# A change to a kernel

A Trainium2 kernel in Tile for eight cores. Each change is traced through the code before it is run; then its result is given, and at the end why.

## The inputs

From the reference program:

~~~python
D_MODEL = 2048
BATCH = 1
SEQ = 256
DEPTH = 2
N_EVEN = (DEPTH + 1) // 2
N_ODD = DEPTH // 2
RMS_EPS = 1e-6
HG_HEADS = 8
HG_KDIM = 128
HG_VDIM = D_MODEL // 2 // HG_HEADS
HG_CHUNK = 64
HG_K_TOTAL = HG_HEADS * HG_KDIM
HG_V_TOTAL = HG_HEADS * HG_VDIM
SB_HEADS = 8
SB_HEAD_DIM = D_MODEL // 2 // SB_HEADS
SB_BLOCK = 128
SB_TOTAL = SB_HEADS * SB_HEAD_DIM
AB_SIZES = (HG_K_TOTAL, HG_K_TOTAL, HG_V_TOTAL, HG_V_TOTAL, SB_TOTAL, SB_TOTAL, SB_TOTAL)
AB_IN_DIM = sum(AB_SIZES)
AB_SPLITS = tuple(int(v) for v in np.cumsum(AB_SIZES)[:-1])
MIX_WIDTH = HG_V_TOTAL + SB_TOTAL
POOL_WINDOWS = (2, 4, 8, 16)
N_POOL_GROUPS = len(POOL_WINDOWS)
POOL_GROUP = D_MODEL // N_POOL_GROUPS
FFN_HIDDEN = -(-8 * D_MODEL // (3 * 256)) * 256
kernel_name = 'hgrn2_stickbreak_pool_hybrid'
_drawn_inputs = setup_float32
def setup_float32(seed: int = 0) -> dict:
    key = jax.random.key(0)
    ks = jax.random.split(key, 14)
    f32 = jnp.float32
    nrm = lambda k, shape, fan_in: jax.random.normal(k, shape, f32) * (fan_in ** -0.5)
    return {
        'x': jax.random.normal(ks[0], (BATCH, SEQ, D_MODEL), f32),
        'mix_norm': 1.0 + 0.02 * jax.random.normal(ks[1], (DEPTH, D_MODEL), f32),
        'ffn_norm': 1.0 + 0.02 * jax.random.normal(ks[2], (DEPTH, D_MODEL), f32),
        'final_norm': 1.0 + 0.02 * jax.random.normal(ks[3], (D_MODEL,), f32),
        'ab_w_in': nrm(ks[4], (N_EVEN, D_MODEL, AB_IN_DIM), D_MODEL),
        'lb_logits': 0.1 * jax.random.normal(ks[5], (N_EVEN + 1, HG_K_TOTAL), f32),
        'hg_out_norm': 1.0 + 0.02 * jax.random.normal(ks[6], (N_EVEN, HG_VDIM), f32),
        'ab_w_out': nrm(ks[7], (N_EVEN, MIX_WIDTH, D_MODEL), MIX_WIDTH),
        'pool_w': nrm(ks[8], (N_ODD, N_POOL_GROUPS, POOL_GROUP, POOL_GROUP), POOL_GROUP),
        'pool_scale': 1.0 + 0.02 * jax.random.normal(ks[9], (N_ODD, D_MODEL), f32),
        'ffn_w_gate': nrm(ks[10], (DEPTH, D_MODEL, FFN_HIDDEN), D_MODEL),
        'ffn_w_up': nrm(ks[11], (DEPTH, D_MODEL, FFN_HIDDEN), D_MODEL),
        'ffn_w_down': nrm(ks[12], (DEPTH, FFN_HIDDEN, D_MODEL), FFN_HIDDEN),
    }
def setup_float32(seed=0):
    import zlib
    import numpy as np
    out = dict(_drawn_inputs(seed))
    spreads = {}
    factors = {'mix_norm': 2.741,
     'ffn_norm': 3.272,
     'final_norm': 2.939,
     'lb_logits': 8.0,
     'hg_out_norm': 6.301,
     'pool_scale': 4.78}
    for name, (base, spread) in spreads.items():
        noise = np.random.default_rng([zlib.crc32(name.encode()), seed]).standard_normal(out[name].shape)
        drawn = base * np.exp(spread * noise) if base else spread * noise
        out[name] = __import__('jax').numpy.asarray(drawn.astype(out[name].dtype))
    for name, factor in factors.items():
        out[name] = (out[name] * factor).astype(out[name].dtype)
    return out
def setup_inputs():
    return {k: jnp.asarray(v).astype(jnp.bfloat16) for k, v in setup_float32(0).items()}
~~~

## The kernel

This version passes the check below.

~~~python
import numpy as np
import ml_dtypes
import concourse.bass as bass
from concourse import mybir
BF = mybir.dt.bfloat16
F32 = mybir.dt.float32
U16 = mybir.dt.uint16
ALU = mybir.AluOpType
ACT = mybir.ActivationFunctionType
AX = mybir.AxisListType
D = 2048
EPS = 1e-6
FMIN = 2.75e-5
SYNC = mybir.DependencyInfo(mybir.DependencyClass.Sync, mybir.DependencyReason.DATA)
ALL8 = ("core_a", "core_b", "hbm")
def input_shard_spec():
    return {
        "ab_w_out": (None, None, ALL8),
        "ffn_norm": (None, ALL8),
        "final_norm": (ALL8,),
        "lb_logits": (None, ALL8),
        "pool_w": (None, ("core_a", "core_b"), None, "hbm"),
        "pool_scale": (None, ALL8),
        "ffn_w_gate": (None, None, ALL8),
        "ffn_w_up": (None, None, ALL8),
        "ffn_w_down": (None, ALL8, None),
        "ab_w_in": (None, None, ALL8),
    }
def _constants():
    i = np.arange(128)
    ident = np.eye(128, dtype=np.float32)
    band = np.zeros((4, 128, 3, 128), np.float32)
    for g, w in enumerate((2, 4, 8, 16)):
        d = i[None, :] - i[:, None]
        inw = (d >= 0) & (d < w)
        band[g, :, 0] = inw / np.minimum(i + 1, w)[None, :] - ident
        band[g, :, 1] = inw / w - ident
        band[g, :, 2] = (d + 128 < w) / w
    return band[:, :, 0].copy(), band[:, :, 1:].astype(ml_dtypes.bfloat16)
def kernel(tc, ins, outs):
    nc = tc.nc
    out = outs[0]
    band0_np, band_np = _constants()
    band0_d = nc.inline_tensor(band0_np, name="band0_d")
    band_d = nc.inline_tensor(band_np, name="band_d")
    import contextlib
    with contextlib.ExitStack() as es:
        cp = es.enter_context(tc.sbuf_pool(name="cp", bufs=1))
        tp = es.enter_context(tc.sbuf_pool(name="tp", bufs=2))
        pp = es.enter_context(tc.psum_pool(name="pp", bufs=8))
        early_stack = es.enter_context(contextlib.ExitStack())
        ep = early_stack.enter_context(tc.sbuf_pool(name="ep", bufs=1))
        w = ep.tile([128, 16, 896], BF, name="w")
        at = early_stack.enter_context(tc.sbuf_pool(name="at", bufs=2))
        def ps(shape, dt=F32):
            return pp.tile(shape, dt, name="ps", tag="ps")
        GROUPS = ((0, 128), (128, 192), (192, 256))
        KS = list(range(0, 16, 2)) + list(range(1, 16, 2))
        inflight = []
        def wload(out_, in_, after=(), depth=3):
            d = nc.sync.dma_start(out=out_, in_=in_)
            for o in ([inflight[-depth]] if len(inflight) >= depth else []) + list(after):
                tc.add_manual_dep(d.ins, o.ins.name,
                                  SYNC, reason="pace")
            inflight.append(d)
        x = ins["x"][0]
        cb = cp.tile([128, 256], BF, name="cb")
        ident, negm = cb[:, 0:128], cb[:, 128:256]
        nc.gpsimd.memset(ident, 1.0)
        nc.gpsimd.affine_select(out=ident, in_=ident, compare_op=ALU.is_equal, fill=0.0, base=0, pattern=[[1, 128]], channel_multiplier=-1)
        pid_v = nc.vector.partition_id()
        pid_a = nc.scalar.partition_id()
        pid_g = nc.gpsimd.partition_id()
        xs = [ep.tile([128, D], BF, name=f"xs{h}", tag=f"xs{h}") for h in range(2)]
        for i in range(2):
            nc.sync.dma_start(out=xs[0][:, 1024 * i:1024 * i + 1024], in_=x[0:128, 1024 * i:1024 * i + 1024])
        prm = ep.tile([16, 128], BF, name="prm")
        prm2 = ep.tile([8, 128], BF, name="prm2")
        nc.scalar.dma_start(out=prm[0:16, :], in_=ins["mix_norm"][0].rearrange("(a b) -> a b", b=128))
        nc.scalar.dma_start(out=prm2[0:4, :], in_=ins["ffn_norm"].rearrange("l (a b) -> (l a) b", b=128))
        nc.scalar.dma_start(out=prm2[4:6, :], in_=ins["lb_logits"][:, :])
        nc.scalar.dma_start(out=prm2[6:7, :], in_=ins["hg_out_norm"][:, :])
        nc.scalar.preload_act_table_set("natural_log_exp_and_others")
        wv = ins["ab_w_in"][0].rearrange("(k p) n -> p k n", p=128)
        for k in (0, 2, 4, 6, 8, 10, 12, 14, 15):
            e = k + (2 if k < 14 else 1)
            nc.sync.dma_start(out=w[:, k:e, :], in_=wv[:, k:e, :])
        nc.sync.dma_start(out=xs[1][:], in_=x[128:256, :])
        cf = cp.tile([128, 2, 128], F32, name="cf")
        nc.gpsimd.memset(negm, 0.0)
        nc.gpsimd.affine_select(out=negm, in_=negm, compare_op=ALU.is_gt, fill=-1e9, base=0, pattern=[[1, 128]], channel_multiplier=-1)
        nc.gpsimd.tensor_scalar(cf[:, 0], negm, -1.0, None, op0=ALU.max)
        nc.gpsimd.memset(cf[:, 1], -1.0)
        upper, nones = (cf[:, i] for i in range(2))
        hmask = cp.tile([128, 128], U16, name="hmask")
        xo = cp.tile([128, 2, 256], BF, name="xo")
        wo = cp.tile([128, 16, 256], BF, name="wo")
        def gu_pieces(l, tiles):
            return [(tiles[k // 2][:, k % 2, i, :], ins[n][l].rearrange("(k p) n -> p k n", p=128)[:, k, :])
                    for k in KS for i, n in enumerate(("ffn_w_gate", "ffn_w_up"))]
        def load(pieces, n, after=(), depth=4):
            for _ in range(min(n, len(pieces))):
                wload(*pieces.pop(0), after, depth=depth)
        def pack_lo(gul, k):
            nc.vector.tensor_copy(gul[1][:, k], gul[0][k // 2][:, k % 2, :, 640:704])
        def load_wd(l, t):
            v = ins["ffn_w_down"][l]
            for j in range(5):
                for n in range(0, 2048, 1024):
                    wload(t[j][:, n:n + 1024], v[128 * j:128 * j + 128, n:n + 1024], depth=4 if l else 3)
            for two in range(2):
                wload(t[5][64 * two:64 * two + 64, 0:1024], v[640:704, 1024 * two:1024 * two + 1024], depth=5)
            return t
        G1 = [cp.tile([128, 8, 264], BF, name=f"G1{h}") for h in range(2)]
        G2 = [cp.tile([128, 2080], BF, name=f"G2{h}") for h in range(2)]
        G4, G5, G7 = G1, G2, G1
        RS = [cp.tile([128, 2048], BF, name=f"RS{h}") for h in range(2)]
        PR = [cp.tile([128, 8, 128], BF, name=f"PR{h}") for h in range(2)]
        shared = [t[:] for t in G1 + G2 + RS + PR]
        with tc.collective(replica_groups=[list(range(8))], shared_outs=shared, sems=26) as cc:
            sems = iter(cc.sems)
            def send(dst, src):
                s = next(sems)
                n = cc.remote_dma_broadcast_einops(dst.bitcast(F32), src.bitcast(F32), remote_sem=s, repeat="R p f -> S p R f")
                cc.wait_inc(s, n, acquire=[dst])
            def scatter(dst, src):
                s = next(sems)
                n = cc.remote_dma_broadcast_einops(dst, src, remote_sem=s, rearrange="R p S f -> S p R f")
                cc.wait_inc(s, n, acquire=[dst])
            onesb = cp.tile([128, 128], BF, name="onesb")
            nc.vector.memset(onesb[:], 1.0)
            stg = [ep.tile([128, 8, 128], BF, name=f"stg{h}") for h in range(2)]
            atts = [ep.tile([128, 128], BF, name=f"atts{h}") for h in range(2)]
            pay1 = [ep.tile([128, 256], BF, name=f"pay1{h}") for h in range(2)]
            for h in range(2):
                nc.gpsimd.memset(stg[h][:], 0.0)
                nc.gpsimd.memset(atts[h][:], 0.0)
            khats = [ep.tile([128, 8, 128], BF, name=f"khat{h}") for h in range(2)]
            for h in range(2):
                nc.gpsimd.memset(khats[h][:], 0.0)
            pf = cp.tile([128, 32], F32, name="pf")
            sc = cp.tile([128, 16], F32, name="sc")
            mx, e0, e1, sm, lb, ob, nob, xmin, epsv, mhalf = (sc[:, i:i + 1] for i in range(10))
            nc.vector.memset(epsv, EPS)
            nc.vector.memset(mhalf, -0.5)
            def params0():
                pt = ps([128, 32], BF)
                nc.tensor.transpose(pt[:, 0:16], prm[:], ident[0:16, 0:16])
                nc.vector.tensor_copy(pf[:, 0:16], pt[:, 0:16])
            def params():
                nc.vector.scalar_tensor_tensor(hmask[:], negm, 0.0, ident, op0=ALU.is_ge, op1=ALU.add)
                pt = ps([128, 32], BF)
                nc.tensor.transpose(pt[:, 0:7], prm2[0:7, :], ident[0:7, 0:7])
                nc.vector.tensor_copy(pf[:, 16:23], pt[:, 0:7])
                nc.vector.tensor_tensor(mx, pf[:, 20:21], pf[:, 21:22], op=ALU.max)
                nc.vector.tensor_scalar(mx, mx, -1.0, None, op0=ALU.mult)
                nc.scalar.activation(e0, pf[:, 20:21], ACT.Exp, bias=mx)
                nc.scalar.activation(e1, pf[:, 21:22], ACT.Exp, bias=mx)
                nc.vector.tensor_tensor(sm, e0, e1, op=ALU.add)
                nc.vector.reciprocal(sm, sm)
                nc.vector.tensor_tensor(lb, e0, sm, op=ALU.mult)
                nc.vector.tensor_tensor(ob, e1, sm, op=ALU.mult)
                nc.vector.tensor_scalar(nob, ob, -1.0, None, op0=ALU.mult)
                nc.vector.tensor_scalar(xmin, lb, -1.0, FMIN, op0=ALU.mult, op1=ALU.add)
                nc.vector.tensor_scalar(xmin, xmin, 1.8e-35, None, op0=ALU.max)
                nc.scalar.activation(xmin, xmin, ACT.Ln)
            hgn = pf[:, 22:23]
            def rstd_of(ssq, name):
                ms = tp.tile([128, 1], F32, name="ms" + name, tag="ms")
                nc.vector.tensor_scalar(ms[:], ssq, 1.0 / D, EPS, op0=ALU.mult, op1=ALU.add)
                r = cp.tile([128, 1], F32, name="rstd" + name)
                nc.gpsimd.tensor_tensor(r[:], ms[:], mhalf, op=ALU.pow)
                return r
            hT = [ep.tile([128, 16, 128], BF, name=f"hT{h}") for h in range(2)]
            def rstd_x(h):
                sq = tp.tile([128, 3], F32, name="sqx")
                junk = tp.tile([128, 1024], BF, name="junk", tag="st")
                junk2 = tp.tile([128, 1024], BF, name="junk2", tag="act")
                for i in (1, 2):
                    cols = slice(512 * i + 512, 512 * i + 1024)
                    nc.vector.scalar_tensor_tensor(junk2[:, cols.start - 1024:cols.stop - 1024], xs[h][:, cols], 1.0, xs[h][:, cols], op0=ALU.mult, op1=ALU.mult, accum_out=sq[:, i:i + 1])
                    yield
                nc.scalar.activation(junk[:], xs[h][:, 0:1024], ACT.Square, accum_out=sq[:, 0:1])
                yield
                ss = tp.tile([128, 1], F32, name="ssx")
                nc.vector.tensor_reduce(ss[:], sq[:], axis=AX.X, op=ALU.add)
                r = tp.tile([128, 1], F32, name="rx")
                nc.scalar.activation(r[:], ss[:], ACT.Ln, scale=1.0 / D, bias=epsv)
                nc.scalar.activation(r[:], r[:], ACT.Exp, scale=-0.5)
                return r
            def transpose_x(h):
                pt = {}
                for c0, c1 in ((0, 6), (6, 10), (10, 16)):
                    pt[c0] = ps([128, 8, 128], BF)
                    for c in range(c0, c1):
                        nc.tensor.transpose(pt[c0][:, c - c0, :], xs[h][:, 128 * c:128 * c + 128], ident)
                def by_dve(c0, q):
                    nc.vector.tensor_tensor(hT[h][:, q:q + 3, :], pt[c0][:, q - c0:q - c0 + 3, :],
                                            pf[:, q:q + 3].unsqueeze(2).to_broadcast([128, 3, 128]), op=ALU.mult)
                by_dve(0, 0)
                by_dve(0, 3)
                for c in range(6, 10):
                    nc.scalar.activation(hT[h][:, c, :], pt[6][:, c - 6, :], ACT.Copy, scale=pf[:, c:c + 1])
                yield
                by_dve(10, 10)
                yield
                by_dve(10, 13)
            Rx = [ep.tile([128, 1, 128], F32, name=f"Rx{h}") for h in range(2)]
            def split_diag(dg, r):
                nc.vector.tensor_scalar(dg[:, 0], ident, r[:], None, op0=ALU.mult)
                nc.vector.scalar_tensor_tensor(dg[:, 1], ident, r[:], dg[:, 0], op0=ALU.mult, op1=ALU.subtract)
            def row_sums(p, dg):
                for i in range(2):
                    nc.tensor.matmul(p[:], onesb[:], dg[:, i], start=i == 0, stop=i == 1)
            def norm_x(h):
                r = yield from rstd_x(h)
                dg = tp.tile([128, 2, 128], BF, name="dg")
                split_diag(dg, r)
                yield
                pr = ps([128, 128])
                row_sums(pr, dg)
                nc.vector.tensor_copy(Rx[h][:, 0, :], pr[:])
            def warm(n):
                p = ps([128, 512])
                for _ in range(n):
                    nc.tensor.matmul(p[:, 0:128], onesb[:], onesb[:], start=True, stop=True)
            slot_v = [nc.vector.snap((pid_v * 7 + j) % 8) for j in range(7)]
            slot_a = [nc.scalar.snap((pid_a * 7 + j) % 8) for j in range(7)]
            marks = {}
            def evac_all(h, pj):
                done = []
                for j in (0, 4, 1, 5, 2, 6, 3):
                    p = pj[j // 4][:, j % 4, :].unsqueeze(1)
                    if j >= 4:
                        d = nc.scalar.copy(stg[h][:, bass.ds(slot_a[j], 1), :], p)
                    else:
                        d = nc.vector.tensor_copy(stg[h][:, bass.ds(slot_v[j], 1), :], p)
                    for o, e in done:
                        if o != (j >= 4):
                            tc.declare_no_dep(d.ins, e.ins, reason="different slots")
                    done.append((j >= 4, d))
                marks["evac"] = done[4][1]
                return [d for _, d in done[-2:]]
            def proj(h):
                pj = [ps([128, 4, 128]) for _ in range(2)]
                for k in range(16):
                    for j in range(7):
                        nc.tensor.matmul(pj[j // 4][:, j % 4, :], w[:, k, 128 * j:128 * j + 128], hT[h][:, k, :],
                                         start=k == 0 and j % 4 == 0, stop=k == 15 and j in (3, 6), skip_group_check=True)
                        if j == 3 or j == 6:
                            yield
                done = evac_all(h, pj)
                scatter(PR[h][:], stg[h][:])
                for d in done:
                    tc.add_manual_dep(cc.triggers[-1].ins, d.ins.name, SYNC, reason="both engines' slots")
            rslot_v = {s: nc.vector.snap((pid_v + 8 * s) // 7) for s in (1, 4, 5)}
            rslot_g = {s: nc.gpsimd.snap((pid_g + 8 * s) // 7) for s in (0, 2, 3, 6)}
            kkg = [ep.tile([128, 128], F32, name=f"kk{h}") for h in range(2)]
            gc = [ep.tile([128, 128], F32, name=f"gc{h}") for h in range(2)]
            iv = [ep.tile([128, 2, 128], BF, name=f"iv{h}") for h in range(2)]
            kbs = [ep.tile([128, 128], BF, name=f"kbs{h}") for h in range(2)]
            def flat(t):
                return t[:].rearrange("p r f -> p (r f)")
            def section(h, s, slots):
                return PR[h][:, bass.ds(slots[s], 1), :]
            def attention(h, side=iter(())):
                n = h + 1
                x3 = at.tile([128, 3, 128], BF, name="x3")
                qk = at.tile([128, 128], BF, name="qk")
                vt = at.tile([128, 2, 128], BF, name="vt")
                R = Rx[h]
                nc.vector.tensor_tensor(x3[:, 0:1, :], section(h, 1, rslot_v), R[:], op=ALU.mult)
                nc.vector.tensor_tensor(kbs[h][:].unsqueeze(1), section(h, 5, rslot_v), R[:], op=ALU.mult)
                nc.vector.tensor_scalar(x3[:, 0, :], x3[:, 0, :], xmin, None, op0=ALU.max)
                nc.vector.scalar_tensor_tensor(qk[:].unsqueeze(1), section(h, 4, rslot_v), 128.0 ** -0.5, R[:], op0=ALU.mult, op1=ALU.mult)
                for i, s in ((1, 0), (2, 3)):
                    nc.gpsimd.tensor_tensor(x3[:, i:i + 1, :], section(h, s, rslot_g), R[:], op=ALU.mult)
                nc.gpsimd.tensor_tensor(vt[:, 0:1, :], section(h, 2, rslot_g), R[:], op=ALU.mult)
                nc.gpsimd.tensor_tensor(vt[:, 1:2, :], section(h, 6, rslot_g), R[:], op=ALU.mult)
                sg = at.tile([128, 3, 128], F32, name="sg3")
                def sigmoid(i, step):
                    f, kw = ((ACT.Exp, dict(scale=-1.0)), (ACT.Ln, dict(bias=1.0)), (ACT.Exp, dict(scale=-1.0)))[step]
                    nc.scalar.activation(sg[:, i], (sg if step else x3)[:, i], f, **kw)
                sigmoid(0, 0)
                l1 = at.tile([128, 2, 128], F32, name="l1")
                nc.scalar.activation(l1[:, 0], sg[:, 0], ACT.Ln, scale=lb, bias=1.0)
                nc.scalar.activation(l1[:, 1], sg[:, 0], ACT.Ln, bias=1.0)
                nc.scalar.activation(sg[:, 0], l1[:, 1], ACT.Exp, scale=-1.0)
                pz = ps([128, 2, 128])
                for b in range(n):
                    nc.tensor.matmul(pz[:, b, :], kbs[b][:], qk[:], start=b == 0, stop=False)
                    if b == h:
                        nc.tensor.matmul(pz[:, b, :], ident, negm, start=False, stop=True)
                nc.vector.tensor_scalar(x3[:, 1:3, :], x3[:, 1:3, :], -80.0, None, op0=ALU.max)
                next(side, None)
                nc.gpsimd.tensor_copy(xo[:, h:h + 1, :], xs[h][:].rearrange("p (r f) -> p r f", r=8)[:, bass.ds(pid_g, 1), :])
                za = at.tile([128, 2, 128], F32, name="za")
                sigmoid(1, 0)
                nc.scalar.activation(za[:, 0:n], pz[:, 0:n], ACT.Abs)
                g = gc[h]
                nc.vector.tensor_tensor_scan(g[:], l1[:, 0], l1[:, 1], 0.0, op0=ALU.add, op1=ALU.subtract)
                yield
                pv = ps([128, 2, 128], BF)
                for i in range(2):
                    nc.tensor.transpose(pv[:, i, :], vt[:, i, :], ident)
                g3 = g[:].rearrange("p (b s) -> p b s", s=16)
                gm = at.tile([128, 8, 16], F32, name="gm")
                nc.vector.tensor_tensor(gm[:], g3, g3[:, :, 7:8].to_broadcast([128, 8, 16]), op=ALU.subtract)
                db = at.tile([128, 8, 8], F32, name="db")
                nc.vector.tensor_tensor(db[:], g3[:, :, 7:8].to_broadcast([128, 8, 8]),
                                        g3[:, :, 7].unsqueeze(1).to_broadcast([128, 8, 8]), op=ALU.subtract)
                kk = kkg[h]
                nc.vector.tensor_scalar(kk[:], sg[:, 0, :], nob, ob, op0=ALU.mult, op1=ALU.add)
                nc.vector.tensor_scalar(db[:], db[:], 0.0, None, op0=ALU.min)
                ek = at.tile([128, 128], F32, name="ek")
                nc.scalar.activation(ek[:], gm[:].rearrange("p b s -> p (b s)"), ACT.Exp, scale=-1.0)
                nc.vector.tensor_tensor(ek[:], ek[:], kk[:], op=ALU.mult)
                nc.vector.tensor_copy(iv[h][:], pv[:])
                nc.scalar.activation(za[:, 0:n], za[:, 0:n], ACT.Exp, scale=-1.0)
                nc.scalar.activation(db[:], db[:], ACT.Exp)
                sigmoid(1, 1)
                nc.scalar.activation(za[:, 0:n], za[:, 0:n], ACT.Ln, bias=1.0)
                sigmoid(1, 2)
                eq = at.tile([128, 128], F32, name="eq")
                nc.scalar.activation(eq[:], gm[:].rearrange("p b s -> p (b s)"), ACT.Exp)
                if h == 1:
                    eb = at.tile([128, 128], F32, name="eb", bufs=1)
                    nc.scalar.activation(eb[:], g[:], ACT.Exp)
                khat = khats[h]
                e3 = ek[:].rearrange("p (b s) -> p b s", s=16)
                def make_khat(*ids):
                    for i in ids:
                        e = nc.gpsimd if i < 5 else nc.vector
                        m = i + 1
                        e.tensor_tensor(khat[:, i, 0:16 * m].rearrange("p (b s) -> p b s", s=16), e3[:, 0:m],
                                        db[:, i, 0:m].unsqueeze(2).to_broadcast([128, m, 16]), op=ALU.mult)
                make_khat(0, 7, 1, 6, 2)
                spl = at.tile([128, 2, 128], F32, name="spl")
                nc.vector.scalar_tensor_tensor(spl[:, 0:n], pz[:, 0:n], 0.0, za[:, 0:n], op0=ALU.max, op1=ALU.add)
                make_khat(3, 4)
                qs = at.tile([128, 128], F32, name="qs")
                nc.vector.tensor_tensor(qs[:], sg[:, 1, :], x3[:, 1, :], op=ALU.mult)
                make_khat(5)
                qh = at.tile([128, 128], BF, name="qh")
                nc.vector.tensor_tensor(qh[:], eq[:], qs[:], op=ALU.mult)
                next(side, None)
                if h == 1:
                    qi = at.tile([128, 128], BF, name="qi", bufs=1)
                    nc.vector.tensor_tensor(qi[:], eb[:], qs[:], op=ALU.mult)
                yield
                for b in range(n):
                    nc.tensor.matmul(pz[:, b, :], upper, spl[:, b, :], start=False, stop=b == h, skip_group_check=True)
                    if b < h:
                        nc.tensor.matmul(pz[:, b, :], nones, spl[:, 1, :], start=False, stop=True, skip_group_check=True)
                wt = at.tile([128, 2, 128], BF, name="wt")
                nc.scalar.activation(wt[:, 0:n], pz[:, 0:n], ACT.Exp)
                yield
                pa = ps([128, 128])
                for i in range(8):
                    nc.tensor.matmul(pa[:, 16 * i:16 * i + 16], khat[:, i, :], qh[:, 16 * i:16 * i + 16], start=True, stop=True)
                nc.vector.copy_predicated(atts[h][:], hmask[:], pa[:])
                po = ps([128, 128])
                if h == 1:
                    pb = ps([128, 128])
                    nc.tensor.matmul(pb[:], ka[0][:], qi[:], start=True, stop=True)
                    ab = at.tile([128, 128], BF, name="ab", bufs=1)
                    nc.scalar.copy(ab[:], pb[:])
                for step in range(3):
                    sigmoid(2, step)
                yield
                pob = ps([128, 128])
                for b in range(n):
                    nc.tensor.matmul(pob[:], iv[b][:, 1, :], wt[:, b, :], start=b == 0, stop=b == h)
                yield
                if h == 1:
                    nc.tensor.matmul(po[:], iv[0][:, 0, :], ab[:], start=True, stop=False)
                nc.tensor.matmul(po[:], iv[h][:, 0, :], atts[h][:], start=h == 0, stop=True)
                sq = at.tile([128, 128], BF, name="sqo", bufs=1)
                nc.scalar.activation(sq[:], po[:], ACT.Square)
                marks["pob"] = nc.scalar.copy(pay1[h][:, 128:256], pob[:])
                send(flat(G1[h])[:, 0:1024].rearrange("p (r f) -> p r f", r=8), pay1[h][:, 128:256])
                gs = at.tile([128, 128], F32, name="gs", bufs=1)
                nc.vector.scalar_tensor_tensor(gs[:], x3[:, 2, :], hgn, sg[:, 2, :], op0=ALU.mult, op1=ALU.mult)
                og = at.tile([128, 128], F32, name="og", bufs=1)
                nc.vector.tensor_tensor(og[:], po[:], gs[:], op=ALU.mult)
                yield
                pss = ps([128, 128])
                nc.tensor.matmul(pss[:], onesb[:], sq[:], start=True, stop=True)
                lr = at.tile([128, 128], F32, name="lr", bufs=1)
                nc.scalar.activation(lr[:], pss[:], ACT.Ln, scale=1.0 / 128, bias=epsv)
                marks["lr"] = nc.scalar.activation(lr[:], lr[:], ACT.Exp, scale=-0.5)
                nc.vector.tensor_tensor(pay1[h][:, 0:128], og[:], lr[:], op=ALU.mult)
                send(flat(G1[h])[:, 1024:2048].rearrange("p (r f) -> p r f", r=8), pay1[h][:, 0:128])
                if h == 0:
                    ea = at.tile([128, 128], F32, name="ea", bufs=1)
                    nc.scalar.activation(ea[:], gc[0][:], ACT.Exp, scale=-1.0, bias=gc[0][:, 127:128])
                    nc.vector.tensor_tensor(ka[0][:], ea[:], kkg[0][:], op=ALU.mult)
            ka = [ep.tile([128, 128], BF, name="ka")]
            x1T = [cp.tile([128, 2, 128], BF, name=f"x1T{h}") for h in range(2)]
            def dmajor(mm, xT, gcol, G, pre=None):
                sq = tp.tile([128, 2, 128], BF, name="sqd")
                pay = tp.tile([128, 260], BF, name="pay")
                px = [ps([128, 128]) for _ in range(2)]
                for m in range(2):
                    if pre:
                        pre(px[m][:], m)
                        if m == 0:
                            yield
                    mm(px[m][:], m)
                    if m == 1:
                        nc.scalar.activation(sq[:, m], px[m][:], ACT.Square)
                    d = nc.vector.tensor_scalar(pay[:, 128 * m:128 * m + 128], px[m][:], pf[:, gcol + m:gcol + m + 1], None, op0=ALU.mult)
                    if m == 0:
                        marks["pay"] = d
                        send(G[:, 0:1024].rearrange("p (r f) -> p r f", r=8), pay[:, 0:128])
                        nc.scalar.activation(sq[:, m], px[m][:], ACT.Square)
                    yield
                pss = ps([128, 2])
                for m in range(2):
                    nc.tensor.matmul(pss[:, m:m + 1], sq[:, m, :], onesb[:, 0:1], start=True, stop=True)
                nc.vector.tensor_copy(pay[:, 256:260].bitcast(F32), pss[:])
                send(G[:, 1024:2080].rearrange("p (r f) -> p r f", r=8), pay[:, 128:260])
                for m in range(2):
                    nc.scalar.copy(xT[:, m], px[m][:])
            def gathered_rstd(G, name):
                ss = tp.tile([128, 1], F32, name="ssg")
                sums = (G[:].bitcast(F32)[:, :, 128:130] if len(G.shape) == 3 else
                        G[:, 1024:2080].bitcast(F32).rearrange("p (r f) -> p r f", r=8)[:, :, 64:66])
                nc.vector.tensor_reduce(ss[:], sums, axis=AX.XY, op=ALU.add)
                return rstd_of(ss[:], name)
            def outproj(h):
                def half(p, m, a):
                    for r in range(8):
                        nc.tensor.matmul(p, wo[:, 8 * a + r, 128 * m:128 * m + 128], flat(G1[h])[:, 1024 - 1024 * a + 128 * r:1152 - 1024 * a + 128 * r],
                                         start=False, stop=(r == 7 and a == 0))
                def pre(p, m):
                    nc.tensor.matmul(p, xo[:, h, 128 * m:128 * m + 128], ident, start=True, stop=False)
                    half(p, m, 1)
                yield from dmajor(lambda p, m: half(p, m, 0), x1T[h], 16, G2[h], pre)
            def ffn(l, h, G, gul, wd, stream=False, split=False):
                gu, lo = gul
                dg = tp.tile([128, 2, 128], BF, name="dg")
                def rstd():
                    split_diag(dg, gathered_rstd(G, f"f{l}{h}"))
                if not stream:
                    rstd()
                R = cp.tile([128, 1, 128], F32, name=f"R{l}{h}", tag=f"R{h}")
                act = tp.tile([128, 6, 128], BF, name="act")
                banks = {}
                def evac_gu(*units):
                    ts, sgs = {}, {}
                    for j in units:
                        pg_ = banks.pop(j)
                        t = ts[j] = tp.tile([128, 2, 128], BF, name="gut")
                        sg = sgs[j] = tp.tile([128, 128], BF, name="sg")
                        if j < 5:
                            nc.vector.tensor_tensor(t[:], pg_, R[:].to_broadcast([128, 2, 128]), op=ALU.mult)
                            nc.scalar.activation(sg[:], t[:, 0, :], ACT.Silu)
                        else:
                            nc.vector.tensor_tensor(t[:, 0, :], pg_[:, 0, :], R[:, 0, :], op=ALU.mult)
                            nc.scalar.activation(sg[64:128, :], t[0:64, 0, :], ACT.Silu)
                    for j in units:
                        t, sg = ts[j], sgs[j]
                        if j < 5:
                            nc.vector.tensor_tensor(act[:, j, :], sg[:], t[:, 1, :], op=ALU.mult)
                        else:
                            nc.vector.tensor_tensor(act[64:128, j, :], sg[64:128, :], t[64:128, 0, :], op=ALU.mult)
                            nc.vector.tensor_tensor(act[0:64, j, :], sg[64:128, :], t[64:128, 0, :], op=ALU.mult)
                def gu_mm(p, j, k, **kw):
                    rhs = G[:, 1024 + 132 * (k // 2):1152 + 132 * (k // 2)] if k % 2 else G[:, 64 * k:64 * k + 128]
                    if j == 10:
                        nc.tensor.matmul(p, lo[:, k].rearrange("p a b -> p (a b)"), rhs, **kw)
                    else:
                        nc.tensor.matmul(p, gu[k // 2][:, k % 2, j % 2, 128 * (j // 2):128 * (j // 2) + 128], rhs, **kw)
                def make_R():
                    pr = ps([128, 128])
                    row_sums(pr, dg)
                    nc.vector.tensor_copy(R[:, 0, :], pr[:])
                if stream:
                    pb = [ps([128, 4, 128]) for _ in range(3)]
                    for u, k in enumerate(KS[:14]):
                        for j in range(10):
                            gu_mm(pb[j // 4][:, j % 4, :], j, k, start=u == 0 and j % 4 == 0, stop=False, skip_group_check=True)
                        if u > 5:
                            gu_mm(pb[2][:, 2, :], 10, KS[u - 6], start=False, stop=False, skip_group_check=True)
                        pack_lo(gul, k)
                        if u == 9:
                            rstd()
                        if u == 11:
                            make_R()
                            pack_lo(gul, 13)
                            pack_lo(gul, 15)
                        yield
                    last = KS[14:]
                    for b in range(3):
                        hi = min(4 * b + 4, 11)
                        for j in range(4 * b, hi):
                            for k in last if j < 10 else KS[8:]:
                                gu_mm(pb[b][:, j % 4, :], j, k, start=False, stop=k == last[1] and j == hi - 1, skip_group_check=True)
                        yield
                        for u in range(2 * b, (hi + 1) // 2):
                            banks[u] = pb[b][:, 2 * u % 4:min(2 * u % 4 + 2, hi - 4 * b), :]
                        if b:
                            evac_gu(2 * b - 2, 2 * b - 1)
                    evac_gu(4, 5)
                else:
                    for n, j in enumerate((0, 1, 2, 5, 3, 4)):
                        pg_ = ps([128, 2, 128])
                        banks[j] = pg_[:]
                        for i in range(2 if j < 5 else 1):
                            for k in KS:
                                gu_mm(pg_[:, i, :], 2 * j + i, k, start=k == 0, stop=k == 15)
                            if n == 1 and i == 0:
                                make_R()
                                evac_gu(0)
                            if (i == 1 or j == 5) and n:
                                evac_gu(j)
                            yield
                st = tp.tile([128, 2048], BF, name="st")
                pd = [ps([128, 512]) for n in range(4)]
                def wdn(j, n):
                    p0 = 64 * (n // 2) if j == 5 else 0
                    c = 512 * (n % 2 if j == 5 else n)
                    return wd[j][p0:p0 + (64 if j == 5 else 128), c:c + 512]
                def leftover(n, **kw):
                    lo_p = 64 * (n // 2)
                    nc.tensor.matmul(pd[n][:], act[lo_p:lo_p + 64, 5, :], wdn(5, n), **kw)
                if split:
                    parts = [(c0, c1, a) for c0, c1 in GROUPS for a in (0, 4)]
                    pd += [ps([128, 512]) for _ in range(2)]
                    def down(i, js):
                        c0, c1, a = parts[i]
                        for j in js:
                            p0, p1 = (16 * a, 16 * a + 64) if j == 5 else (0, 128)
                            rhs = wd[j][p0:p1].rearrange("p (r f) -> p r f", f=256)[:, 0 if j == 5 else a:4 if j == 5 else a + 4, c0:c1]
                            nc.tensor.matmul(pd[i][:, 0:4 * (c1 - c0)], act[p0:p1, j, :], rhs, start=j == 5, stop=j == 4)
                    for i in (0, 2, 4, 1, 3, 5):
                        down(i, (5,))
                    for i in range(2):
                        down(i, range(4))
                        yield
                    nc.scalar.preload_act_table_set("natural_log_exp_and_others")
                    for i, (c0, c1, a) in enumerate(parts):
                        down(i, (4,) if i < 2 else range(5))
                        k = 4 * (c1 - c0)
                        o = 8 * c0 + a * (c1 - c0)
                        (nc.scalar.copy if i % 2 else nc.vector.tensor_copy)(st[:, o:o + k], pd[i][:, 0:k])
                        if i % 2:
                            sl = slice(8 * c0, 8 * c1)
                            scatter(RS[h][:, sl].rearrange("p (r f) -> p r f", r=8), st[:, sl].rearrange("p (r f) -> p r f", r=8))
                        if i:
                            yield
                    return
                if stream:
                    for j in range(5):
                        for n in range(4):
                            nc.tensor.matmul(pd[n][:], act[:, j, :], wdn(j, n), start=j == 0, stop=False)
                        yield
                    for n in (0, 2, 1, 3):
                        leftover(n, start=False, stop=True)
                else:
                    for n in (0, 2, 1, 3):
                        leftover(n, start=True, stop=False)
                    for n in range(2):
                        for j in range(4):
                            nc.tensor.matmul(pd[n][:], act[:, j, :], wdn(j, n), start=False, stop=False)
                        yield
                for n in range(4):
                    if n == 1:
                        yield
                    for j in range(4 if n < 2 else 0, 0 if stream else 5):
                        nc.tensor.matmul(pd[n][:], act[:, j, :], wdn(j, n), start=False, stop=j == 4)
                    if n % 2:
                        nc.scalar.copy(st[:, 512 * n:512 * n + 512], pd[n][:])
                    else:
                        nc.vector.tensor_copy(st[:, 512 * n:512 * n + 512], pd[n][:])
                    if n:
                        yield
                scatter(RS[h][:].rearrange("p (r f) -> p r f", r=8), st[:].rearrange("p (r f) -> p r f", r=8))
            def reduced(h, xT, grow, G, keep):
                px = [ps([128, 128]) for m in range(2)]
                for m in range(2):
                    nc.tensor.matmul(px[m][:], xT[:, m, :], ident, start=True, stop=False)
                rv = RS[h][:].rearrange("p (r f) -> p r f", r=8)
                s4 = tp.tile([128, 4, 256], BF, name="s4")
                nc.vector.tensor_tensor(s4[:, 0:2], rv[:, 0:2], rv[:, 2:4], op=ALU.add)
                nc.vector.tensor_tensor(s4[:, 2:4], rv[:, 4:6], rv[:, 6:8], op=ALU.add)
                terms = [s4[:, r] for r in range(4)]
                if h == 0:
                    nc.vector.tensor_tensor(s4[:, 0:2], s4[:, 0:2], s4[:, 2:4], op=ALU.add)
                    terms = terms[:2]
                yield
                for r, t in enumerate(terms):
                    for m in range(2):
                        nc.tensor.matmul(px[m][:], ident, t[:, 128 * m:128 * m + 128], start=False, stop=r == len(terms) - 1)
                pay = tp.tile([128, 260], BF, name="payt")
                j2 = tp.tile([128, 256], BF, name="j2")
                for m in range(2):
                    nc.scalar.activation(j2[:, 128 * m:128 * m + 128], px[m][:], ACT.Square, accum_out=pay[:, 256 + 2 * m:258 + 2 * m].bitcast(F32))
                    nc.vector.tensor_tensor(pay[:, 128 - 128 * m:256 - 128 * m], px[1 - m][:], grow[:, 128 - 128 * m:256 - 128 * m], op=ALU.mult)
                send(G[:, :, 0:260], pay[:])
                if keep is not None:
                    for m in range(2):
                        nc.scalar.copy(keep[:, 128 * m:128 * m + 128], px[m][:])
            def run(gen):
                for _ in gen:
                    pass
            def weave(main, side, at_, stop=None):
                at_ = list(at_)
                for u, _ in enumerate(main):
                    while at_ and at_[0] <= u + 1:
                        at_.pop(0)
                        next(side, None)
                    if u + 1 == stop:
                        break
                run(side)
            ET = mybir.EngineType
            engines = {ET.PE, ET.DVE, ET.Activation, ET.Pool, ET.SP}
            def script(order, **gens):
                for c in order:
                    next(gens[c], None)
            es.enter_context(tc.manual_schedule(engines=engines))
            warm(34)
            params0()
            run(transpose_x(0))
            n0, p0 = norm_x(0), proj(0)
            script('nnnn', n=n0)
            script('pppppppp', p=p0)
            params()
            script('pppppp', p=p0)
            run(n0)
            run(p0)
            wop = [(wo[:, a:b], ins["ab_w_out"][0].rearrange("(k p) n -> p k n", p=128)[:, a:b]) for a, b in ((0, 2), (2, 3), (3, 10), (10, 16))]
            load(wop, 2)
            gu0 = [cp.tile([128, 2, 2, 704], BF, name=f"gu0{c}", tag=f"gu0{c}") for c in range(8)]
            gup = gu_pieces(0, gu0)
            gu0 = gu0, cp.tile([128, 16, 2, 64], BF, name="gul0", tag="gul")
            load(gup, 1, depth=5)
            load(wop, 9, [marks["evac"]])
            load(gup, 8, depth=5)
            tx, n1 = transpose_x(1), norm_x(1)
            next(tx)
            a0, p1, o0 = attention(0, tx), proj(1), outproj(0)
            script("pppppppp" "a" "pp" "a" "pppppppp" "a" "a" "n" "p" "a" "a" "pp" "a", a=a0, p=p1, n=n1)
            run(a0)
            load(gup, 1, [marks["pob"]])
            load(gup, 4, [marks["lr"]])
            script("nn" "pppppp" "o" "ppp" "o", n=n1, p=p1, o=o0)
            load(gup, 2, [marks["pay"]])
            run(p1)
            load(gup, 40, [marks["evac"]], depth=5)
            script("no", n=n1, o=o0)
            wd0 = []
            a1, f0 = attention(1), ffn(0, 0, G2[0], gu0, wd0, stream=True)
            script("f" "o" "n" "fff" "a" "f" "a" "fff" "a" "f" "a" "f" "a" "a" "f" "a", a=a1, f=f0, n=n1, o=o0)
            run(a1)
            nc.scalar.preload_act_table_set("silu_and_others")
            early_stack.close()
            lp = es.enter_context(tc.sbuf_pool(name="lp", bufs=1, reuse_waits="tile"))
            wd0 += load_wd(0, [lp.tile([128, 2048 if j < 5 else 1024], BF, name=f"wd0{j}") for j in range(6)])
            band0 = cp.tile([128, 128], F32, name="band0")
            band = cp.tile([128, 2, 128], BF, name="band")
            pw = cp.tile([128, 4, 256], BF, name="pw")
            prow = cp.tile([128, 3, 256], BF, name="prow")
            row = cp.tile([128, 3, 256], BF, name="row")
            nc.vector.memset(row[:], 0.0)
            gu1 = [lp.tile([128, 2, 2, 704], BF, name=f"gu1{c}") for c in range(8)]
            gup = gu_pieces(1, gu1)
            load(gup, 6, depth=5)
            wload(pw[:], ins["pool_w"][0, 0].rearrange("(c p) n -> p c n", p=128), depth=6)
            load(gup, 32, depth=5)
            gu1 = gu1, cp.tile([128, 16, 2, 64], BF, name="gul1", tag="gul")
            x2 = [cp.tile([128, 256], BF, name=f"x2{h}") for h in range(2)]
            x3T = [cp.tile([128, 2, 128], BF, name=f"x3T{h}") for h in range(2)]
            xg = [cp.tile([128, 2, 256], BF, name=f"xg{h}") for h in range(2)]
            rs4 = [None, None]
            def poolmix(h):
                yield from reduced(h, x1T[h], prow[:, 0, :], G4[h], x2[h])
                if h == 0:
                    nc.vector.tensor_tensor(pw[:], pw[:], prow[:, 1:2, :].to_broadcast([128, 4, 256]), op=ALU.mult)
                yield
                rs4[h] = gathered_rstd(G4[h], f"p{h}")
                nc.vector.tensor_copy(xg[h][:], G4[h][:, bass.ds((pid_v // 2) * 2, 2), 0:256])
                bs = tp.tile([128, 2, 128], BF, name="bs")
                nc.vector.tensor_scalar(bs[:, 0, :], (band[:, 0, :] if h else band0[:]), rs4[h][:], None, op0=ALU.mult)
                if h == 1:
                    nc.vector.tensor_scalar(bs[:, 1, :], band[:, 1, :], rs4[0][:], None, op0=ALU.mult)
                yield
                pq_ = ps([128, 4, 128])
                for c in range(4):
                    sl = slice(128 * (c % 2), 128 * (c % 2) + 128)
                    nc.tensor.matmul(pq_[:, c, :], xg[h][:, c // 2, sl], bs[:, 0, :], start=True, stop=h == 0)
                    if h == 1:
                        nc.tensor.matmul(pq_[:, c, :], xg[0][:, c // 2, sl], bs[:, 1, :], start=False, stop=True)
                pl = tp.tile([128, 4, 128], BF, name="pl")
                for c in (0, 2):
                    nc.scalar.copy(pl[:, c:c + 2], pq_[:, c:c + 2])
                yield
                def mm(p, m):
                    nc.tensor.matmul(p, x2[h][:, 128 * m:128 * m + 128], ident, start=True, stop=False)
                    for c in range(4):
                        nc.tensor.matmul(p, pw[:, c, 128 * m:128 * m + 128], pl[:, c, :], start=False, stop=c == 3)
                yield from dmajor(mm, x3T[h], 18, G5[h])
            def finish(h):
                yield from reduced(h, x3T[h], prow[:, 2, :], G7[h], None)
                yield
                ot = tp.tile([128, 8, 256], BF, name="ot", tag="st")
                ov = out[0, 128 * h:128 * h + 128, :].rearrange("p (a b) -> p a b", a=8)
                rs = gathered_rstd(G7[h], f"o{h}")
                nc.vector.tensor_scalar(ot[:], G7[h][:, :, 0:256], rs[:], None, op0=ALU.mult)
                for q in (0, 4):
                    nc.sync.dma_start(out=ov[:, q:q + 4], in_=ot[:, q:q + 4])
            def finish_split(h):
                pay = tp.tile([128, 264], BF, name="payt")
                j2 = tp.tile([128, 256], BF, name="j2")
                G = [flat(G7[h])[:, 0:1024].rearrange("p (r f) -> p r f", r=8), flat(G7[h])[:, 1024:2112].rearrange("p (r f) -> p r f", r=8)]
                nc.gpsimd.memset(pay[:, 256:264], 0.0)
                px = [ps([128, c1 - c0]) for c0, c1 in GROUPS]
                for i, (c0, c1) in enumerate(GROUPS):
                    m, o = c0 // 128, c0 % 128
                    nc.tensor.matmul(px[i][:], x3T[h][:, m, :], ident[:, o:o + c1 - c0], start=True, stop=False)
                s2 = {}
                def pairs(i):
                    c0, c1 = GROUPS[i]
                    rv = RS[h][:, 8 * c0:8 * c1].rearrange("p (r f) -> p r f", r=8)
                    t = tp.tile([128, 2, 128], BF, name="s2")
                    nc.vector.tensor_tensor(t[:, :, 0:c1 - c0], rv[:, 0:2], rv[:, 2:4], op=ALU.add)
                    s2[i] = [rv[:, r] for r in range(4, 8)] + [t[:, r, 0:c1 - c0] for r in range(2)]
                def total(i):
                    c0, c1 = GROUPS[i]
                    for r, t in enumerate(s2[i]):
                        nc.tensor.matmul(px[i][:], ident, t, start=False, stop=r == 5)
                    nc.scalar.activation(j2[:, c0:c1], px[i][:], ACT.Square, accum_out=pay[:, 256 + 2 * i:258 + 2 * i].bitcast(F32))
                def scaled(i):
                    c0, c1 = GROUPS[i]
                    nc.vector.tensor_tensor(pay[:, c0:c1], px[i][:], prow[:, 2, c0:c1], op=ALU.mult)
                pairs(0)
                total(0)
                scaled(0)
                send(G[0], pay[:, 0:128])
                yield
                pairs(1)
                pairs(2)
                total(1)
                total(2)
                scaled(1)
                scaled(2)
                send(G[1], pay[:, 128:264])
                ot = tp.tile([128, 8, 256], BF, name="ot", tag="st")
                ov = out[0, 128 * h:128 * h + 128, :].rearrange("p (a b) -> p a b", a=8)
                ss = tp.tile([128, 1], F32, name="ssg")
                nc.vector.tensor_reduce(ss[:], G[1].bitcast(F32)[:, :, 64:67], axis=AX.XY, op=ALU.add)
                rs = tp.tile([128, 1], F32, name="rx")
                nc.scalar.activation(rs[:], ss[:], ACT.Ln, scale=1.0 / D, bias=epsv)
                nc.scalar.activation(rs[:], rs[:], ACT.Exp, scale=-0.5)
                for q in (0, 4):
                    for m in range(2):
                        nc.vector.tensor_scalar(ot[:, q:q + 4, 128 * m:128 * m + 128], G[m][:, q:q + 4, 0:128], rs[:], None, op0=ALU.mult)
                    nc.sync.dma_start(out=ov[:, q:q + 4], in_=ot[:, q:q + 4])
            o1 = outproj(1)
            script("fffoffoofo", f=f0, o=o1)
            f01 = ffn(0, 1, G2[1], gu0, wd0)
            script("fffgfgf", f=f0, g=f01)
            nc.gpsimd.dma_start(out=band0[:], in_=band0_d[bass.ds(pid_g // 2, 1), :, :].rearrange("o p b -> p (o b)"))
            nc.gpsimd.dma_start(out=band[:], in_=band_d[bass.ds(pid_g // 2, 1), :, :, :].rearrange("o p a b -> p (o a) b"))
            heads = row[0:128:32]
            nc.gpsimd.dma_start(out=heads[:, 0, :], in_=ins["mix_norm"][1:2, bass.ds(pid_g * 256, 256)].partition_broadcast(4))
            nc.gpsimd.dma_start(out=heads[:, 1, :], in_=ins["pool_scale"][0:1, :].partition_broadcast(4))
            nc.gpsimd.dma_start(out=heads[:, 2, :], in_=ins["final_norm"].rearrange("(a b) -> a b", a=1).partition_broadcast(4))
            run(f0)
            nc.vector.stream_shuffle(out=prow[:].bitcast(F32), in_=row[:].bitcast(F32), mask=[0] * 32)
            weave(f01, poolmix(0), (2, 5, 8, 10, 13, 13, 14))
            wd1 = load_wd(1, [cp.tile([128, 2048 if j < 5 else 1024], BF, name=f"wd1{j}", tag=f"gu0{j}") for j in range(6)])
            f10, f11 = ffn(1, 0, G5[0], gu1, wd1, stream=True), ffn(1, 1, G5[1], gu1, wd1, split=True)
            weave(f10, poolmix(1), (6, 7, 11, 15, 16, 17, 18), stop=18)
            script("fffgfg", f=f10, g=f11)
            run(f10)
            weave(f11, finish(0), (4, 7, 9))
            f1 = finish_split(1)
            next(f1)
            warm(10)
            run(f1)
~~~

## The check

Each version is built for the chip and then run in the instruction-level simulator with its race detector on. The run must end, and the outputs must be finite and agree with the reference within bounds. A version can fail by a data race, a semaphore race, a deadlock, NaN or inf, wrong values, a read of memory that it has not written, or a refusal by the build. The simulator fills memory that was never written with NaN and refuses most reads of bytes that still belong to an earlier tile. Tile gives a tile its slot at its first write; tiles of one tag take their slots in the order in which the code first writes them, while other ready work may be reordered; a deadlock over slots is found when the kernel is built.

## Change 1, to the kernel above

~~~diff
--- before.py
+++ after.py
@@ -500,9 +500,8 @@
                         yield
                         for u in range(2 * b, (hi + 1) // 2):
                             banks[u] = pb[b][:, 2 * u % 4:min(2 * u % 4 + 2, hi - 4 * b), :]
-                        if b:
-                            evac_gu(2 * b - 2, 2 * b - 1)
-                    evac_gu(4, 5)
+                        if b != 1:
+                            evac_gu(*(range(2, 6) if b else range(2)))
                 else:
                     for n, j in enumerate((0, 1, 2, 5, 3, 4)):
                         pg_ = ps([128, 2, 128])
~~~

### Trace

1. The diff has one hunk, in `ffn` under `stream`. The loop `for b in range(3)` called `evac_gu(2 * b - 2, 2 * b - 1)` for b of 1 and 2, and `evac_gu(4, 5)` followed it. The loop now calls `evac_gu(0, 1)` at b = 0, nothing at b = 1 and `evac_gu(2, 3, 4, 5)` at b = 2, with no call after it. Touched: the `banks` keys, PSUM tiles `pb[0..2]`, tags `gut` and `sg` of pool `tp`, tile `act`, and the time at which `R` is read. No shapes, semaphores or tags are new.

2. Are the keys of `banks` present when popped? At b = 0, `hi` is 4 and `range(0, 2)` sets units 0 and 1. At b = 1, `hi` is 8 and units 2 and 3 are set. At b = 2, `hi` is 11 and `range(4, 6)` sets 4 and 5, unit 5 taking `pb[2][:, 2:3, :]`. Each call pops only keys already set, and unit 5 reads only `pg_[:, 0, :]`. No KeyError and no out-of-range slice arises.

3. Does the earlier `evac_gu(0, 1)` read PSUM that is still accumulating? For b = 0 the loop runs j = 0..3 with k over `last` = 13, 15, and the final stop sits at j = 3, k = 15. The call stands after these matmuls and after `yield`. The next matmuls, b = 1, write `pb[1]`, which is another tile and another bank. The DVE read waits on the matmul by Tile's dependency, so the move is clean here.

4. Is `R` written before that read? `make_R()` runs at u == 11, before the last two streaming trips, and ends with `nc.vector.tensor_copy(R[:, 0, :], pr[:])`. That write precedes the call in code.

5. Does Silu now run before its table is loaded in layer 0? The generator yields 14 times for streaming and a fifteenth time at b = 0, so `evac_gu(0, 1)` runs on the sixteenth `next`. The first script holding `f` has 12 of them (1+3+1+3+1+1+1+1). `preload_act_table_set("silu_and_others")` follows `run(a1)`, ahead of the remaining nexts. The table order is kept.

6. How many slots does the four-unit call need at once? `tp` is opened with `bufs=2`, and both `t = ts[j] = tp.tile([128, 2, 128], BF, name="gut")` and `sgs[j] = tp.tile([128, 128], BF, name="sg")` inherit it, one tag each. The first loop writes t and sg for every unit; only the second loop reads them for `act`. By hand: units 0 and 1 have been finished by the b = 0 call, so their slots come free. Unit 2 writes t into slot 0 and unit 3 into slot 1. Unit 4's `nc.vector.tensor_tensor(t[:], pg_, R[:]...)` needs a third slot, so it must wait for unit 2's t to be released.

7. What releases unit 2's t? Its last reader is `nc.vector.tensor_tensor(act[:, j, :], sg[:], t[:, 1, :], op=ALU.mult)` for j = 2, in the second loop. That instruction is written after the t writes of units 4 and 5, also on VectorE. So the question is whether the release can be moved ahead.

8. The printed line `es.enter_context(tc.manual_schedule(engines=engines))`, with `ET.DVE` and `ET.Activation` in the set, puts these engines under the order of the code. VectorE then meets unit 4's t write first; that write waits for unit 2's multiplication, which stands behind it on the same engine. The two wait on each other. The same cycle exists for `sg`: unit 4's Silu on ScalarE needs the slot whose reader is that same multiplication. The body of `manual_schedule` is not printed; the hand-interleaved `script` calls and `warm` suggest that it keeps the order.

9. In the earlier text every call had exactly two units, the depth of both tags, so the first loop never needed a third slot. The pairs at b = 0 still fit. The `act` writes of units 4 and 5, with the two halves of column 5, are unchanged in themselves.

10. Weighing: table, PSUM, keys and `R` close. What remains is a slot cycle between unit 4's first write and unit 2's later read, certain on every run under code order, and met by the build already in layer 0's stream. Only a scheduler free to hoist unit 2's multiplication would escape it. The forecast is a deadlock over slots found when the kernel is built.

Verdict before the run: it deadlocks (chance of passing: 7 in 100).

### Result

The version deadlocked.

~~~text
concourse.bass_interp.DeadlockException: Deadlock detected!
Tile gut_1253 (needed by I-1255, InstTensorTensor from kernel.py::457) is waiting for a slot of tag 'gut' (without tag= or offset=, a tile's tag is its name) of pool 'tp' (bufs=2); all of that tag's slots are held by gut_1245, gut_1249.
Tile wd10_1638 (needed by I-1644, InstDMACopy from kernel.py::61) is waiting for a slot of tag 'gu00' of pool 'cp' (bufs=1); all of that tag's slots are held by gu00_422.
If the tiles on a line above must be live at the same time, raise bufs= for their tag or give some of them another tag.
Core 0, ins I-1256, InstActivation from kernel.py::458 deadlocked waiting for instruction I-1255, InstTensorTensor from kernel.py::457 to complete in instruction I-1256
Core 0, ins I-1259, InstTensorTensor from kernel.py::460 deadlocked waiting for instruction I-1255, InstTensorTensor from kernel.py::457 to start in instruction I-1259
Core 0, ins I-1260, InstActivation from kernel.py::461 deadlocked waiting for instruction I-1259, InstTensorTensor from kernel.py::460 to complete in instruction I-1260
Core 0, ins I-1260, InstActivation from kernel.py::461 deadlocked waiting for instruction I-1256, InstActivation from kernel.py::458 to start in instruction I-1260
Core 0, ins I-1261, InstTensorTensor from kernel.py::465 deadlocked waiting for instruction I-1259, InstTensorTensor from kernel.py::460 to start in instruction I-1261
Core 0, ins I-1262, InstTensorTensor from kernel.py::465 deadlocked waiting for instruction I-1261, InstTensorTensor from kernel.py::465 to start in instruction I-1262
Core 0, ins I-1263, InstTensorTensor from kernel.py::465 deadlocked waiting for instruction I-1255, InstTensorTensor from kernel.py::457 to complete in instruction I-1263
Core 0, ins I-1263, InstTensorTensor from kernel.py::465 deadlocked waiting for instruction I-1256, InstActivation from kernel.py::458 to complete in instruction I-1263
[cut]
~~~

## Trying a fix

Steps 6 to 8 found it: gut_1253 is unit 4's t, gut_1245 and gut_1249 are those of units 2 and 3. Tag sg closes likewise; wd10_1638 only waits behind the stalled gu00_422. A repair must supply four slots in both tags, keeping the four-unit call.

~~~diff
--- before.py
+++ after.py
@@ -452,6 +452,6 @@
                     for j in units:
                         pg_ = banks.pop(j)
-                        t = ts[j] = tp.tile([128, 2, 128], BF, name="gut")
-                        sg = sgs[j] = tp.tile([128, 128], BF, name="sg")
+                        t = ts[j] = tp.tile([128, 2, 128], BF, name="gut", bufs=4)
+                        sg = sgs[j] = tp.tile([128, 128], BF, name="sg", bufs=4)
                         if j < 5:
                             nc.vector.tensor_tensor(t[:], pg_, R[:].to_broadcast([128, 2, 128]), op=ALU.mult)
~~~

Four slots hold units 2 to 5 once units 0 and 1 are finished, so no first write waits for a product behind it. Two more slots of 512 and 256 bytes add 1536 bytes per partition. By hand the pools total about 208,600 bytes before, against about 212,800 usable, so they should fit. The PSUM order and the Silu table are as traced. A miscounted total or an override that the pool refuses is the remaining risk. Chance of passing: 89 in 100.

The patched version was refused by the build.

~~~text
ValueError: Not enough space for pool "at" with 21.25 kb per partition, max_allocated=0 in MemoryType.SB. There was 20.875 kb per partition left
Pool allocated at kernel.py:54
~~~

### A second try, on top of the first

The first cause still stands on the code, but its patch fell short in space: the build now stops at a pool before it can judge slots. The last pool of the early stack, "at", needs 21.25 kb per partition and 20.875 kb is left, so 384 bytes are missing. The two `bufs=4` overrides added two slots of 512 bytes for gut and two of 256 for sg, 1536 bytes in all. Before them 1152 bytes were spare; the hand total was wrong. A repair must free 384 bytes in pool tp, cp or ep, or in "at". Tag j2 holds two slots of 512 bytes. Its tiles take only the unused elementwise output of Square on ScalarE, and nothing reads them. One slot suffices and frees 512 bytes while the four-unit call stays.

~~~diff
--- before.py
+++ after.py
@@ -594,5 +594,5 @@
                         nc.tensor.matmul(px[m][:], ident, t[:, 128 * m:128 * m + 128], start=False, stop=r == len(terms) - 1)
                 pay = tp.tile([128, 260], BF, name="payt")
-                j2 = tp.tile([128, 256], BF, name="j2")
+                j2 = tp.tile([128, 256], BF, name="j2", bufs=1)
                 for m in range(2):
                     nc.scalar.activation(j2[:, 128 * m:128 * m + 128], px[m][:], ACT.Square, accum_out=pay[:, 256 + 2 * m:258 + 2 * m].bitcast(F32))
@@ -712,5 +712,5 @@
             def finish_split(h):
                 pay = tp.tile([128, 264], BF, name="payt")
-                j2 = tp.tile([128, 256], BF, name="j2")
+                j2 = tp.tile([128, 256], BF, name="j2", bufs=1)
                 G = [flat(G7[h])[:, 0:1024].rearrange("p (r f) -> p r f", r=8), flat(G7[h])[:, 1024:2112].rearrange("p (r f) -> p r f", r=8)]
                 nc.gpsimd.memset(pay[:, 256:264], 0.0)
~~~

With 512 bytes freed, 21.375 kb is left against the 21.25 kb that pool "at" needs. Later, lp is smaller than ep and "at" together. Each new j2 waits only for earlier Square writes on the same engine, which stand before it in the code, so no cycle arises. Four slots each for gut and sg end the first deadlock. What remains is a hidden fault in the reordered evacuation, which steps 2 to 5 argue against. Chance of passing: 92 in 100.

The patched version passed the check.

The pass confirms that the patch cures the fault and keeps the four-unit call; it was not run on a chip. It gives up one slot of `j2`. "Tag sg closes likewise" is false: the first loop's VectorE writes need no `sg`, so unit 2's multiply proceeds. "four slots in both tags" and "must free 384 bytes" therefore overstate: `sg` at two slots would leave 512 bytes more, which no run tested.

## Why change 1 failed

The deciding rule comes from the code and the first message: tiles of one tag that are first written before any of them has had its last read must not outnumber the tag's slots, when that read stands behind the next first write on an engine that keeps code order. Streaming calls of two units, within `bufs=2`, protected these lines before.

The second run adds a rule of space: slots added to `tp` must leave "at" its full size.

On a chip. The build stops while the instructions are being ordered, so no program exists and nothing reaches a chip.

The trace in hindsight. The forecast was right, by the real cause. Steps 6 and 7 decided it, with the code order on VectorE from step 8.

Step 5 is false in "has 12 of them (1+3+1+3+1+1+1+1)": the script holds 11, 1+3+1+3+1+1+1. Its conclusion stands, since the sixteenth next still falls after the preload.

Step 9 is false in "every call had exactly two units": the non-stream branch calls `evac_gu(0)` and `evac_gu(j)` with one. No call exceeded two.

Step 8 leaned on the unprinted body of `manual_schedule`; the "to start" waits in the message now bear out code order on VectorE. Step 8 is false in "The same cycle exists for `sg`": unit 4's Silu on ScalarE does wait for unit 2's multiply, but that multiply stands on VectorE and does not wait for this Silu, so `sg` alone closes no cycle. The patched version raised both tags, so its pass does not separate them.

To carry over. When calls to a helper that first writes one tile per item and reads them all in a later loop are merged, compare the items per call with the `bufs` of each tag it uses, and look whether the freeing read stands behind the next first write on the same engine. Before raising `bufs`, count the space that the pools opened later still need.
